# A change to a kernel

A Trainium2 kernel in raw Bass. Each change is traced through the code before it is run; then its result is given, and at the end why.

## The inputs

From the reference program:

~~~python
D_MODEL = 1024
BATCH = 1
SEQ = 256
DEPTH = 1
HEAD_DIM = 64
DA_HEADS = 4
DA_QK = DA_HEADS * 2 * HEAD_DIM
DA_V = DA_HEADS * 2 * HEAD_DIM
NA_HEADS = 8
NA_W = NA_HEADS * HEAD_DIM
GRID_W = 64
NA_ROWS = 8
NA_COLS = 16
Q_BLOCK = 128
D_FF = int(math.ceil(8 * D_MODEL / 3 / 256) * 256)
IN_COLS = 2 * DA_QK + DA_V + 3 * NA_W + 2 * D_MODEL
EPS = 1e-6
NEG = -1e30
MLA_HEADS = 8
MLA_NOPE_DIM = 64
MLA_ROPE_DIM = 32
MLA_QK_DIM = MLA_NOPE_DIM + MLA_ROPE_DIM
MLA_V_DIM = 64
MLA_WIDTH = MLA_HEADS * MLA_V_DIM
MLA_Q_RANK = 384
MLA_KV_RANK = 256
ROPE_THETA = 10000.0
GLA_HEADS = 4
GLA_DV = D_MODEL // 2
GLA_DK = GLA_DV // 2
GLA_HEAD_K = GLA_DK // GLA_HEADS
GLA_HEAD_V = GLA_DV // GLA_HEADS
GLA_GATE_RANK = 16
GLA_GATE_TAU = 16.0
GLA_CHUNK = 64
D_FF_2 = -(-8 * D_MODEL // (3 * 256)) * 256
NORM_EPS = 1e-6
IN_SIZES = (MLA_Q_RANK, MLA_KV_RANK, MLA_ROPE_DIM,
            GLA_DK, GLA_DK, GLA_DV, GLA_GATE_RANK, GLA_DV,
            D_MODEL, D_MODEL)
def setup_inputs(seed=0):
    out = dict(first_inputs(seed))
    for name, value in second_inputs(seed + 1).items():
        if name != "x":
            out[name + "_2"] = value
    return out
def setup_inputs(seed=0):
    import zlib
    import numpy as np
    out = dict(_drawn_inputs(seed))
    spreads = {}
    factors = {'subln_w': 3.056,
     'rpb': 2.714,
     'post_mix_w': 2.982,
     'pre_ffn_w': 3.124,
     'post_ffn_w': 4.538,
     'ln_mix_2': 6.456,
     'mla_norm_cq_2': 8.0,
     'mla_norm_ckv_2': 8.0,
     'gla_b_gate_2': 6.942,
     'gla_norm_2': 8.0,
     'ln_ffn_2': 16.566,
     'final_norm_2': 8.075}
    for name, (base, spread) in spreads.items():
        noise = np.random.default_rng([zlib.crc32(name.encode()), seed]).standard_normal(out[name].shape)
        drawn = base * np.exp(spread * noise) if base else spread * noise
        out[name] = __import__('jax').numpy.asarray(drawn.astype(out[name].dtype))
    for name, factor in factors.items():
        out[name] = (out[name] * factor).astype(out[name].dtype)
    return out
~~~

## The kernel

This version passes the check below. Parts that the changes do not touch are left out, as marked.

~~~python
import math
from contextlib import ExitStack
import concourse.bass as bass
from concourse import mybir
F32 = mybir.dt.float32
F32R = mybir.dt.float32r
BF16 = mybir.dt.bfloat16
I32 = mybir.dt.int32
U32 = mybir.dt.uint32
ALU = mybir.AluOpType
ACT = mybir.ActivationFunctionType
AX = mybir.AxisListType
P = 128
SEQ = 256
TOKS = SEQ // P
D = 1024
KD = D // P
D_FF = 2816
KF = D_FF // P
EPS = 1e-6
FAR = 1e30
BIG = 3e38
DA_HEADS, NA_HEADS, HD = 4, 8, 64
GRID, NA_ROWS, NA_COLS = 64, 8, 16
RPB_ROW, RPB_HEAD = 2 * NA_COLS - 1, (2 * NA_ROWS - 1) * (2 * NA_COLS - 1)
RPB_SPAN = 5 * RPB_ROW + GRID
MLA_H, NOPE, ROPE, MLA_QK, MLA_V = 8, 64, 32, 96, 64
Q_RANK, KV_RANK = 384, 256
GLA_H, GLA_DK, GLA_DV, GLA_CHUNK = 4, 64, 128, 64
LEVELS = (32, 16, 8, 4, 2, 1)
GAIN_COLS = {"pre_mix_w": (0, 8), "pre_ffn_w": (8, 8), "ln_mix_2": (16, 8), "ln_ffn_2": (24, 8),
             "mla_norm_cq_2": (32, 3), "mla_norm_ckv_2": (35, 2), "subln_w": (37, 1), "gla_norm_2": (38, 1)}
N_GAIN = 39
RING = 9
TILED = ("na", "mla")
PIECES = (slice(0, 512), slice(512, 768), slice(768, 1024))
SUPER = [
# ... lines 38 to 63 left out
SC = {s[0]: s for s in SUPER}
# ... lines 65 to 78 left out
PER = {"up5": 2, "up25": 2, "gla_qk": 2}
def banks(name):
    if name in ("up5", "up25"):
        return ((512, 0),)
    return ((384, 0), (304, 384)) if name == "latent" else tuple((p[2], p[3]) for p in SC[name][3])
FIRST, UNITS = {}, []
# ... lines 85 to 87 left out
def unit_of(name, kt):
    return FIRST[name] + kt // PER.get(name, 1)
def last_strip(name, kt):
    return (kt + 1) % PER.get(name, 1) == 0
def width_of(name):
    return sum(p[2] for p in SC[name][3])
def strips(u):
    name, kt = UNITS[u]
    w = width_of(name)
    return [(kt + j, j * w, w) for j in range(PER.get(name, 1))]
def loads(u):
    name, kt = UNITS[u]
    out = []
    for m, c, w, d in sorted(SC[name][3], key=lambda p: p[3]):
        if out and out[-1][0] == m and out[-1][2] + out[-1][3] == c:
            out[-1][3] += w
        else:
            out.append([m, kt, c, w, d])
    return out
def timeline(last=None):
    out = []
    def do(*step):
        return ("do",) + step
# ... lines 111 to 123 left out
    def run(name, sizes, after={}, halves=False):
        first, n = 0, SC[name][2]
        for size in sizes:
            for t in range(TOKS):
                kts = range(first, first + size)
                if halves and t == TOKS - 1 and first + size == n:
                    for b in range(3):
                        out.extend(("mm", name, t, kt, b) for kt in kts)
                        out.append(("take_half", name, t, b))
                    continue
                for kt in kts:
                    out.append(("mm", name, t, kt, None))
                    out.extend(after.get((t, kt), ()))
                if first + size == n:
                    out.append(("take", name, t))
            first += size
    def ffn(up, down, tag, nxt):
        def two_strips(j):
            return [do("ffn_turn", f"{up}{i}", t) for i in (j - 2, j - 1) for t in range(TOKS)]
        run(f"{up}0", [4, 4], {(0, 1): [do("stats", tag, 0)], (0, 2): [do("norm_turn", tag, 1)],
                               (1, 0): [do("stats", tag, 1)]})
        for j in range(1, 6):
            run(f"{up}{j}", [4, 4], {(1, 0): two_strips(j)} if j % 2 == 0 else {})
        after = {(1, 0): two_strips(6)}
        if up == "up":
            after[0, 5] = [do("rope_args")]
            after[0, 7] = [do("rope")]
            after[0, 9] = [do("masks")]
        if nxt:
            after[1, KF - 3] = [do("norm_turn", nxt, 0)]
        run(down, [4, 4, 4, 5, 5], after, halves=nxt is None)
# ... lines 155 to 184 left out
    FIRST_OF = ("share", "q_b_turn", "k_b_turn", "pv", "da_out", "heads_out", "pair", "turn_p", "combine", "score",
# ... lines 186 to 241 left out
def program(nc, known, last, ins, out):
    marks, counts, sems = {}, {}, {}
    steps = timeline(last)
    ctx = ExitStack()
    with ctx:
        def tick(name, key=None, by=1):
            if name not in sems:
                sems[name] = ctx.enter_context(nc.semaphore(name))
            counts[name] = counts.get(name, 0) + by
            marks[name, key] = counts[name]
            return sems[name], by
        def at(name, key=None):
            if name not in sems:
                sems[name] = ctx.enter_context(nc.semaphore(name))
            return sems[name], known.get((name, key), 1) if known else 1
        def last_of(name):
            return sems[name], counts[name]
        def sb(name, shape, dtype=F32, scope=ctx):
            return scope.enter_context(nc.sbuf_tensor(name, shape, dtype))
        hi = sb("weights_high", [P, RING, 1024], F32R)
        with ExitStack() as s:
            raw = sb("weights_raw", [P, RING, 1024], F32, s)
        lo = sb("weights_low", [P, RING, 1024], F32R)
        row = sb("row", [P, TOKS, D])
        hT = [sb("h_high", [P, KD, SEQ], F32R), sb("h_low", [P, KD, SEQ], F32R)]
        yT = [sb("y_high", [P, KD, SEQ], F32R), sb("y_low", [P, KD, SEQ], F32R)]
        gain = sb("gain", [P, D])
        ident = sb("ident", [P, P])
        stats = sb("stats", [P, 256])
        causal = sb("causal", [P, SEQ])
        upto = sb("sum_up_to", [P, P])
        after = sb("sum_after", [P, P])
        lmask = sb("level_mask", [P, 7, GLA_CHUNK])
        gcol = sb("gain_columns", [P, N_GAIN])
        grow = sb("gain_rows", [N_GAIN, P])
        half = sb("minus_half", [P, 4])
        lam = sb("lambda", [P, 4])
# ... lines 279 to 286 left out
        def sb1(name, shape, dtype=F32):
            return sb(name, shape, dtype, att1)
# ... lines 289 to 303 left out
        with ExitStack() as s:
# ... lines 305 to 312 left out
            ED = sb("level_decay", [P, 2, SEQ], F32, s)
            QE = sb("level_decay_2", [P, 2, SEQ], F32, s)
            gz, EDs = QE, (ED, QE, gl)
            AC = sb("gla_attn_parts", [P, 2, 4, GLA_CHUNK], F32, s)
            AT = sb("gla_attn_T", [P, TOKS, 2, 2, 2, GLA_CHUNK], F32, s)
            ST = sb("gla_states", [P, 3, 2, GLA_DV], F32, s)
        with ExitStack() as s:
            gb2 = sb("gates_b2", [P, TOKS, D], F32, s)
            q0T, k0T = (sb(f"{n}_latent_first", [MLA_QK, MLA_H, P], F32, s) for n in "qk")
            q1T = [sb(f"q_latent_{part}", [MLA_QK, MLA_H, P], F32R, s) for part in ("high", "low")]
            kmT = [sb(f"k_latent_{part}", [MLA_QK, MLA_H, SEQ], F32R, s) for part in ("high", "low")]
            PT2 = sb("probs_T_2", [P, 2, 512], F32, s)
        with ExitStack() as s:
            fT = [sb("f_high", [P, KF - KD, SEQ], F32R, s), sb("f_low", [P, KF - KD, SEQ], F32R, s)]
            fe = sb("silu_tmp", [P, 2, TOKS, 512], F32, s)
        with ExitStack() as s:
            sb("three_groups", [P, 11264], F32, s)
            ga2 = sb("gates_a2", [P, TOKS, D], F32, s)
            sil = sb("silu_og_probs_2", [P, TOKS, 512], F32, s)
            T2 = sil
            klr = sb("k_rope_gate_lr", [P, TOKS, ROPE + 16], F32, s)
            kr = klr[:, :, 0:ROPE].rearrange("p t (a d) -> p t a d", a=2)
            lrT = sb("gate_lr_T", [80, P], F32, s)
            ktm = sb("k_latent", [P, TOKS, MLA_H, MLA_QK], F32, s)
            vm = sb("v_latent", [P, TOKS, 512], F32, s)
            rt = sb("rope_tmp", [P, 2, MLA_H, 2, 16], F32, s)
            ob2 = sb("heads_2", [P, TOKS, 512], F32, s)
            gb_w = sb("gla_bias_bc", [P, 256], F32, s)
            wg2 = sb("gla_gate2", [80, 256], F32, s)
        acc = ctx.enter_context(nc.psum_tensor("acc", [P, 4, 512], F32))
        aux = [ctx.enter_context(nc.psum_tensor(f"aux{i}", [P, 512], F32)) for i in range(4)]
        def acc_of(t):
            return acc[:, 2 * t:2 * t + 2, :]
        free_col = [0]
        cols = {}
        def stat(key, n=1):
            if key not in cols:
                cols[key] = free_col[0]
                free_col[0] += n
                assert free_col[0] <= 256
            return stats[:, cols[key]:cols[key] + n]
        def operand(name, kt):
            if name in ("branch_a", "mla_o"):
                return yT, kt
            if name in ("branch_b", "gla_o"):
                return yT, 4 + kt
            if name == "uq":
                return yT, kt
            if name == "ukv":
                return yT, 3 + kt
            if name in ("down", "down2"):
                return (yT, kt) if kt < KD else (fT, kt - KD)
            return hT, kt
        OPERAND_READY = {"qk_a": "mix", "branch_a": "y_da", "branch_b": "y_na", "out": "merged", "up0": "ffn",
                         "latent": "mix2", "uq": "latent", "ukv": "latent", "gla_o": "y_gla", "mla_o": "y_mla",
                         "out2": "merged2", "up20": "ffn2"}
        TURN_READY = {"ffn": ("residual", "out"), "mix2": ("residual", "down"), "ffn2": ("residual", "out2")}
# ... lines 370 to 397 left out
        def ahead_of(i, early=0.0):
            n = used_before[i]
            while n < n_units and due[n] <= when[i] + early:
                n += 1
            return n
        names = [s_[0] for s_ in SUPER if FIRST[s_[0]] < n_units]
        def slot_free(u):
            name, kt = UNITS[u]
            return ("mm_done", (name, TOKS - 1)) if kt + PER.get(name, 1) == SC[name][2] else ("weights_used", u)
        def att_q(kind, hb, i, part=0):
            qt, n = divmod(i, 4)
            s_ = slice(qt * P, qt * P + P)
            if kind == "mla":
                return (q1T[part] if qt else q0T)[:, 2 * n + hb, :]
            return (qaT if kind == "da" else qbT)[part][hb * HD:hb * HD + HD, n, s_]
        def att_k(kind, hb, i, part=0):
            qt, n = divmod(i, 4)
            if kind == "mla":
                return (kmT[part] if qt else k0T)[:, 2 * n + hb, :]
            return (kaT if kind == "da" else kbT)[part][hb * HD:hb * HD + HD, n, :]
        def att_keys(kind, i):
            return (i // 4 + 1) * P if kind == "mla" else SEQ
        def paired(kind, i):
            return kind == "mla" and i < 4
        def first_col(kind, i, hb):
            return 256 * (i % 2) + 128 * hb if paired(kind, i) else 256 * hb
# ... lines 424 to 459 left out
        def scores(kind, i, hb):
            if kind == "mla":
                c = first_col(kind, i, hb)
                return aux[bank_of[kind, i]][:, c:c + att_keys(kind, i)]
            return aux[bank_of[kind, i - i % 2 + hb]][:, i % 2 * 256:i % 2 * 256 + SEQ]
# ... lines 465 to 470 left out
            def load_x(t, c, n):
                sp.dma_start(x[:, t, c:c + n], dram["x"][0, t * P:(t + 1) * P, c:c + n])\
                    .then_inc(*tick(f"x_loaded{t}_{c}", None, 16))
            def bc(ap, n=P):
                return ap.to_broadcast([n, ap.shape[-1]]) if ap.shape[0] == 1 else ap
            def load_small(dst, src, key):
                sp.dma_start(dst, src).then_inc(*tick("small_loaded", key, 16))
# ... lines 478 to 541 left out
        def _(act):
            split = [0]
            def advance(n):
                while split[0] < min(n, n_units):
# ... lines 546 to 557 left out
                    for kt, d, w in strips(u):
                        g = gain_col(UNITS[u][0], kt)
                        if g is not None:
                            act.wait_ge(*at("gains", int(g >= KD)))
                        nc.scalar.activation(hi[:, u % RING, d:d + w], raw[:, u % RING, d:d + w], ACT.Copy,
                                             scale=1.0 if g is None else gcol[:, g:g + 1])\
                            .then_inc(*tick("high_ready", (u, kt)))
                    split[0] += 1
            def turned_high(key, bank, n, dst, kt0, t, scale=1.0):
                act.wait_ge(*at("turned", key))
                nc.scalar.activation(dst[0][:, kt0:kt0 + n, t * P:(t + 1) * P],
                                     aux[bank][:, 0:n * P].rearrange("p (k s) -> p k s", k=n), ACT.Copy,
                                     scale=scale).then_inc(*tick("turned_high", key))
            def sum_squares(src, junk, key):
                nc.scalar.activation(junk, src, ACT.Square, accum_out=stat(("ss", key))).then_inc(
                    *tick("sumsq", key))
            def pre_norm(tag, t):
                sum_squares(x[:, t, :], row[:, t, :], (tag, t))
            def scaled(key, t):
                act.wait_ge(*at("rstd", (key, t)))
                return stat(("rstd", (key, t)))
            def take(name, t):
# ... lines 580 to 585 left out
                elif name in ("v_a_q_b", "k_b_v_b"):
                    act.wait_ge(*at("turned", ("qk_a", t, 1) if name == "v_a_q_b" else ("q_b", t)))
                    nc.scalar.activation(row[:, t, 0:512], a1 if name == "v_a_q_b" else a0, ACT.Copy,
                                         scale=scaled("mix", t)).then_inc(*tick("acc_act", (name, t)))
# ... lines 590 to 596 left out
                    nc.scalar.activation(g.rearrange("p (b c) -> p b c", b=2), acc_of(t), ACT.Tanh,
                                         scale=stat(("half", ("mix2", t)))).then_inc(*tick("acc_act", (name, t)))
                elif name in ("out", "down"):
                    junk = fe[:, 0, t, :].bitcast(BF16)
                    sum_squares(acc_of(t), junk.rearrange("p (b c) -> p b c", b=2), ("post_" + name, t))
                elif name.startswith("up"):
                    w = SC[name][3][0][2]
                    j = int(name[-1])
                    if j > 1:
                        act.wait_ge(*at("turned", (name[:-1] + str(j - 2), t)))
                    tag = "ffn2" if len(name) == 4 else "ffn"
                    act.wait_ge(*at("half", (tag, t)))
                    nc.scalar.activation(fe[:, j % 2, t, 0:w], a0[:, 0:w], ACT.Tanh, scale=stat(("half", (tag, t))))\
                        .then_inc(*tick("act", ("ffn_tanh", name, t)))
                elif name == "latent":
                    act.wait_ge(*at("acc_vec", ("latent", t)))
                    junk = ob2[:, t, :].bitcast(BF16)
                    for key, c in (("cq", slice(0, Q_RANK)), ("ckv", slice(Q_RANK, Q_RANK + KV_RANK))):
                        sum_squares(row[:, t, c], junk[:, c], (key, t))
# ... lines 616 to 622 left out
                elif name == "uq":
                    act.wait_ge(*at("turned", ("latent", t, 1)))
                    act.wait_ge(*at("minus_cq", t))
                    nc.scalar.activation(row[:, t, 0:768].rearrange("p (b c) -> p b c", b=2),
# ... lines 627 to 634 left out
                elif name == "down2":
                    act.wait_ge(*at("residual", (name, t, 1)))
                    sum_squares(x[:, t, :], row[:, TOKS - 1, :], ("final", t))
                    act.wait_ge(*at("vec", ("final_gained", "first")))
                    nc.scalar.activation(row[:, t, :], row[:, t, :], ACT.Copy, scale=scaled("final", t))\
                        .then_inc(*tick("normed_first"))
            def take_half(name, t, b):
                c = PIECES[b]
                if b < 2:
                    act.wait_ge(*at("residual", (name, t, b)))
                    sum_squares(x[:, t, c], fe[:, 0, b, 0:c.stop - c.start], ("final", t, b))
                else:
                    act.wait_ge(*at("vec", ("final_gained", b)))
                    nc.scalar.activation(row[:, t, 640:D], row[:, t, 640:D], ACT.Copy,
                                         scale=scaled("final", t)).then_inc(*tick("normed_right"))
                    act.wait_ge(*at("normed_right"))
                    act.dma_start(out[0, t * P:(t + 1) * P, 640:D], row[:, t, 640:D])\
                        .then_inc(*tick("stored_right", None, 16))
            GAIN = {"ffn": ("down", "post_ffn_w"), "mix2": ("final", "final_norm_2")}
            def step(kind, *a):
# ... lines 655 to 679 left out
                elif kind == "qk_a_turn":
                    t, = a
                    act.wait_ge(*at("turned", ("qk_a", t, 1)))
                    nc.scalar.activation(kaT[0][:, :, t * P:(t + 1) * P],
                                         aux[2 * t + 1][:, :].rearrange("p (k s) -> p k s", k=4), ACT.Copy)\
                        .then_inc(*tick("turned_out", ("k_a", t)))
                elif kind == "q_b_turn":
                    t, = a
                    act.wait_ge(*at("turned", ("q_b", t)))
                    nc.scalar.activation(qbT[0][:, :, t * P:(t + 1) * P],
                                         aux[bank_of["q_b", t]][:, :].rearrange("p (k s) -> p k s", k=4),
                                         ACT.Copy, scale=-HD ** -0.5).then_inc(*tick("turned_out", ("q_b", t)))
                elif kind == "k_b_turn":
                    t, = a
                    act.wait_ge(*at("turned", ("k_b", t)))
                    nc.scalar.activation(kbT[0][:, :, t * P:(t + 1) * P],
                                         aux[bank_of["k_b", t]][:, :].rearrange("p (k s) -> p k s", k=4), ACT.Copy)\
                        .then_inc(*tick("turned_out", ("k_b", t)))
                elif kind == "score":
                    kind, i = a
                    n = att_keys(kind, i)
                    T = probs[kind]
# ... lines 702 to 708 left out
                elif kind == "turn_p" and paired(a[0], a[1]):
                    kind, i = a
                    if i % 2 == 0:
                        marks["turned_out", ("p", kind, i)] = counts["turned_out"] + 1
                        return
                    act.wait_ge(*at("turned", ("p", kind, i)))
                    if i >= 2:
                        act.wait_ge(*at("pv_done", (kind, i - 2)))
# ... lines 717 to 720 left out
                elif kind == "turn_p":
                    kind, i = a
                    act.wait_ge(*at("turned", ("p", kind, i)))
                    if i >= 2:
                        act.wait_ge(*at("pv_done", (kind, i - 2)))
# ... lines 726 to 731 left out
                elif kind == "da_out":
# ... lines 733 to 735 left out
                    nc.scalar.activation(row[:, qt, 512 + n * P:512 + n * P + P], aux[bank_of["da", i]][:, 0:P],
                                         ACT.Copy).then_inc(*tick("act", ("da_out", i)))
                    if i >= 2:
                        act.wait_ge(*at("sumsq", ("da_head", i - 2)))
# ... lines 740 to 745 left out
                elif kind == "heads_out" and a[0] in TILED:
                    kind, i = a
                    qt, n = divmod(i, 4)
                    if paired(kind, i):
# ... lines 750 to 753 left out
                        nc.scalar.activation(yT[0][:, n - 1:n + 1, qt * P:(qt + 1) * P],
                                             aux[bank_of[kind, i]][:, 0:2 * P].rearrange("p (k s) -> p k s", k=2),
                                             ACT.Copy).then_inc(*tick("turned_high", ("heads", kind, i)))
                        return
                    act.wait_ge(*at("pv_done", (kind, i)))
                    nc.scalar.activation(yT[0][:, {"na": 4, "mla": 0}[kind] + n, qt * P:(qt + 1) * P],
                                         aux[bank_of[kind, i]][:, 0:P], ACT.Copy)\
                        .then_inc(*tick("turned_high", ("heads", kind, i)))
                elif kind == "turn_y":
                    kind, t = a
                    turned_high(("y", kind, t), bank_of["y", kind, t], 4, yT, {"da": 0, "na": 4, "mla": 0, "gla": 4}[kind], t)
                elif kind == "ffn_turn":
                    name, t = a
                    j = int(name[-1])
                    n = SC[name][3][0][2] // P
                    f = (yT, 4 * j) if j < 2 else (fT, 4 * j - KD)
                    turned_high((name, t), (2 * j + t) % 4, n, f[0], f[1], t)
                elif kind == "latent_turn":
                    t, = a
                    turned_high(("latent", t, 0), 2 * t, 4, yT, 0, t)
                    turned_high(("latent", t, 1), 2 * t + 1, 1, yT, 4, t)
                elif kind == "gla_qk_turn":
                    t, = a
                    act.wait_ge(*at("turned", ("gla_qk", t)))
                    for T, c, s in ((gqT, 0, GLA_DK ** -0.5), (gkT, 256, 1.0)):
                        i = nc.scalar.activation(T[:, :, t * P:(t + 1) * P],
# ... lines 780 to 782 left out
                elif kind == "gate_lr_turn":
                    t, = a
                    act.wait_ge(*at("turned", ("lr", t)))
                    nc.scalar.activation(lrT[64 * t:64 * t + 16, :], aux[2 - t][0:16, 0:P], ACT.Copy)\
                        .then_inc(*tick("turned_out", ("lr", t)))
# ... lines 788 to 811 left out
                elif kind == "attn_blocks":
                    act.wait_ge(*at("vec", ("level", len(LEVELS) - 1)))
                    for c in range(2):
                        s = slice(c * 64, c * 64 + 64)
                        for hb in range(2):
                            nc.scalar.activation(AT[s, :, :, hb, c, :].rearrange("p t f i -> p (t f) i"),
                                                 AC[s, hb, :, :], ACT.Copy).then_inc(*tick("act", "attn_blocks"))
                elif kind == "gla_output":
                    t, = a
                    act.wait_ge(*at("gla_done", ("out", t)))
                    for hb in range(2):
                        nc.scalar.activation(ob2[:, t, :].rearrange("p (f h e) -> p f h e", f=2, h=2)[:, :, hb, :],
                                             aux[bank_of["out", t, hb]][:, 0:2 * P].rearrange("p (f e) -> p f e", f=2),
                                             ACT.Copy).then_inc(*tick("act", ("gla_raw", t)))
                    act.wait_ge(*at("act", ("gla_raw", t)))
                    nc.scalar.activation(gqk[:, t, :], ob2[:, t, :], ACT.Square)\
                        .then_inc(*tick("act", ("gla_sq", t)))
                elif kind == "mla_turn":
                    t, = a
                    for b in range(4):
                        act.wait_ge(*at("turned", ("mla", t, b)))
                        heads = slice(4 * (b % 2), 4 * (b % 2) + 4)
                        first = (k0T if b > 1 else q0T)[:, heads, :]
                        dst = (kmT[0][:, heads, P:SEQ] if b > 1 else q1T[0][:, heads, :]) if t else first
                        nc.scalar.activation(dst,
                                             aux[b][0:MLA_QK, :].rearrange("p (k s) -> p k s", k=4), ACT.Copy)\
                            .then_inc(*tick("turned_high" if t else "turned_out", ("mla", t, b)))
                elif kind == "mla_split":
                    act.wait_ge(*at("turned_out", ("mla", 0, 3)))
                    for h in range(2):
                        heads = slice(4 * h, 4 * h + 4)
                        nc.scalar.activation(kmT[0][:, heads, 0:P], k0T[:, heads, :], ACT.Copy)\
                            .then_inc(*tick("turned_high", ("mla_first", h)))
            def load_gains(name):
                c, n = GAIN_COLS[name]
                src = ins[name].rearrange("a (n p) -> (a n) p", p=P)
                act.dma_start(grow[c:c + n, :], src).then_inc(
                    *tick("first_gain" if c == 0 else "gain_rows", None, 16))
# ... lines 850 to 873 left out
        def _(pe):
# ... lines 875 to 877 left out
            def operand_key(tag, t):
                if tag.startswith("y_"):
                    return ("y", tag[2:], t)
                return (tag, t, 1)
            def fill(n):
                for _ in range(n):
                    nc.tensor.transpose(aux[2][:, 0:P], ident[:, :], ident[:, :])
            def fill_zeros(n):
                for _ in range(n):
                    nc.tensor.matmul(aux[2][:, 0:P], row[:, 0, 0:P], row[:, 0, 0:P], start=True, stop=True)
            def into(bank):
                if bank in reader:
                    pe.wait_ge(*at(*reader[bank]))
            def turn(key, bank, tiles, read):
                into(bank)
                for n, src in enumerate(tiles):
                    w = src.shape[-1]
                    i = nc.tensor.transpose(aux[bank][0:w, n * P:(n + 1) * P], src, ident[:, :])
                i.then_inc(*tick("turned", key))
                reader[bank] = read
            def slices(ap, n):
                return [ap[:, k * P:(k + 1) * P] for k in range(n)]
            ACC_READ = {"qk_a": ("acc_act",), "v_a_q_b": ("acc_act", "acc_vec"), "k_b_v_b": ("acc_act", "acc_vec"),
                        "gate_a2": ("acc_act",), "gate_b2": ("acc_act",), "gla_qk": ("acc_act",),
                        "uq": ("acc_act",), "ukv": ("acc_act", "acc_vec")}
            NORMED = ("mix", "merged", "ffn", "mix2", "merged2", "ffn2")
            def first_products():
                def passes(t, lhs, w):
                    for b in range(2):
                        c = slice(512 * b, 512 * b + 512)
                        if t == 0 and lhs is hT[0]:
                            pe.wait_ge(*at("high_ready" if w is hi else "low_ready", (0, 0) if b else "left"))
                        i = nc.tensor.matmul(acc[:, 2 * t + b, :], lhs[:, 0, t * P:(t + 1) * P], w[:, 0, c],
                                             start=(lhs is hT[0] and w is hi), stop=False)
                    return i
# ... lines 913 to 917 left out
                passes(0, hT[0], lo)
                pe.wait_ge(*at("turned_high", ("x", 1, 0)))
                passes(1, hT[0], hi)
                passes(1, hT[0], lo)
                pe.wait_ge(*at("turned_low", ("x", 1, 0)))
                passes(1, hT[1], hi).then_inc(*tick("weights_used", 0))
            def product(name, t, kt, half_):
# ... lines 925 to 930 left out
                if kt == 0:
                    for s in acc_reader.get(t, ()):
                        pe.wait_ge(*at(*s))
                    if tag in NORMED:
                        pe.wait_ge(*at("turned_high", (tag, t, 0)))
                        late_low = ("turned_low", (tag, t, 0))
                    elif tag:
                        pe.wait_ge(*at("turned_low", operand_key(tag, t)))
                if (name, kt) == ("qk_a", 2):
                    pe.wait_ge(*at("turned_low", ("x", t, 1)))
                if kt == 4 and tag in NORMED:
                    pe.wait_ge(*at("turned_low", (tag, t, 1)))
                if name in ("down", "down2") and kt % 4 == 0:
                    pe.wait_ge(*at("turned_low", (name.replace("down", "up") + str(kt // 4), t)))
                if t == 0:
                    pe.wait_ge(*at("high_ready", (u, kt) if u else "left"))
                (xh, xl), k0 = operand(name, kt)
                sl = slice(t * P, (t + 1) * P)
                if late_low and name != "qk_a":
                    passes = ((xh, hi), (xh, lo), (xl, hi))
                else:
                    passes = ((xh, hi), (xl, hi), (xh, lo))
                for n, (lhs, w) in enumerate(passes):
# ... lines 954 to 988 left out
            def step(kind, *a):
# ... lines 990 to 1066 left out
                elif kind == "turn_p":
                    kind, i = a
                    T = probs[kind]
# ... lines 1070 to 1081 left out
                    if wait_pair:
                        marks["turned", ("p", kind, i)] = counts["turned"] + 1
                        return
                    m.then_inc(*tick("turned", ("p", kind, i)))
                    reader[bank] = ("turned_out", ("p", kind, i))
                elif kind == "pv":
# ... lines 1088 to 1120 left out
                        return
                    reader[bank] = ("turned_low", ("heads", kind, i))
                elif kind == "turn_y":
                    kind, t = a
                    src = {"gla": ob2[:, t, :], "mla": ob2[:, t, :], "da": ob1[:, t, :],
                           "na": row[:, t, 512:1024]}[kind]
                    pe.wait_ge(*at("vec", ("y", kind, t)))
                    turn(("y", kind, t), bank_of["y", kind, t], slices(src, 4), ("turned_low", ("y", kind, t)))
                elif kind == "ffn_turn":
                    name, t = a
                    pe.wait_ge(*at("acc_vec", (name, t)))
                    j = int(name[-1])
                    turn((name, t), (2 * j + t) % 4, slices(fe[:, j % 2, t, :], SC[name][3][0][2] // P),
                         ("turned_low", (name, t)))
                elif kind == "latent_turn":
                    t, = a
                    pe.wait_ge(*at("acc_vec", ("latent", t)))
                    turn(("latent", t, 0), 2 * t, slices(row[:, t, 0:512], 4), ("turned_low", ("latent", t, 0)))
                    turn(("latent", t, 1), 2 * t + 1, slices(row[:, t, 512:640], 1), ("turned_low", ("latent", t, 1)))
                elif kind == "gla_qk_turn":
                    t, = a
                    pe.wait_ge(*at("acc_act", ("gla_qk", t)))
                    turn(("gla_qk", t), 2 + t, slices(gqk[:, t, :], 4), ("turned_out", ("gla_qk", t)))
# ... lines 1144 to 1193 left out
                elif kind == "gla_state":
                    pe.wait_ge(*at("vec", "kdec"))
                    into(2)
                    into(3)
                    pe.wait_ge(*at("acc_vec", ("gla_v_og", 1)))
                    for c, b, col in ((0, 2, 0), (2, 2, 256), (1, 3, 0)):
                        r = slice((c % 2) * 64, (c % 2) * 64 + 64)
# ... lines 1201 to 1244 left out
            fill_zeros(7)
            pe.wait_ge(*at("pool", "ident"))
            pe.wait_ge(*at("first_gain"))
            nc.tensor.transpose(aux[3][:, 0:KD], grow[0:KD, :], ident[0:KD, 0:KD]).then_inc(*tick("gains_turned", 0))
            reader[3] = ("gains", 0)
            for st in steps:
# ... lines 1251 to 1258 left out
        def _(dve):
# ... lines 1260 to 1282 left out
            def then(i):
                i.then_inc(*tick("vec_chain"))
                dve.wait_ge(*last_of("vec_chain"))
            def signal(i, name, key, wait=False):
                i.then_inc(*tick(name, key))
                if wait:
                    dve.wait_ge(*last_of(name))
            def turned_low(key, bank, n, dst, kt0, t, scale=1.0):
                dve.wait_ge(*at("turned_high", key))
                s = slice(t * P, (t + 1) * P)
                nc.vector.scalar_tensor_tensor(dst[1][:, kt0:kt0 + n, s],
                                               aux[bank][:, 0:n * P].rearrange("p (k s) -> p k s", k=n), scale,
                                               dst[0][:, kt0:kt0 + n, s].bitcast(F32), ALU.mult, ALU.subtract)\
                    .then_inc(*tick("turned_low", key))
            def first_strips(k, bank, key):
                high, low = (part[:, k:k + 2, 0:P] for part in hT)
                src = aux[bank][:, 0:2 * P].rearrange("p (k s) -> p k s", k=2)
                dve.wait_ge(*at("turned", key))
                signal(nc.vector.tensor_copy(high, src), "turned_high_vec", key, True)
                nc.vector.tensor_tensor(low, src, high.bitcast(F32), ALU.subtract).then_inc(*tick("turned_low", key))
            def scaled(key, t):
                dve.wait_ge(*at("rstd", (key, t)))
                return stat(("rstd", (key, t)))
            def bcast(ap, n):
                return ap.rearrange("p (k o) -> p k o", o=1).to_broadcast([P, ap.shape[1], n])
            def residual(name, t, c, b):
                src = aux[0][:, 0:256] if b == 2 else acc[:, 2 * t + b, :]
                signal(nc.vector.tensor_tensor(x[:, t, c], src, x[:, t, c], ALU.add), "residual", (name, t, b))
# ... lines 1311 to 1408 left out
                    signal(nc.vector.scalar_tensor_tensor(s, s, 1.0, a1, ALU.add, ALU.mult), "acc_vec", (name, t))
# ... lines 1410 to 1420 left out
            def step(kind, *a):
# ... lines 1422 to 1464 left out
                elif kind == "qk_a_turn":
                    t, = a
                    dve.wait_ge(*at("turned", ("qk_a", t, 0)))
                    s = slice(t * P, (t + 1) * P)
                    signal(nc.vector.tensor_tensor(
# ... lines 1470 to 1489 left out
                elif kind == "score":
                    kind, i = a
                    qt, n = divmod(i, 4)
                    T = probs[kind]
# ... lines 1494 to 1500 left out
                    if i >= 2:
                        dve.wait_ge(*at("turned", ("p", kind, i - 2)))
                    elif kind == "na":
                        dve.wait_ge(*at("turned", ("p", "da", 6 + i)))
                    for hb in range(2):
                        if kind == "da":
# ... lines 1507 to 1517 left out
                elif kind == "combine":
                    i, = a
                    T = T1[:, i % 2, :]
# ... lines 1521 to 1537 left out
                elif kind == "share":
# ... lines 1539 to 1541 left out
                    T = probs[kind][:, i % 2, :]
# ... lines 1543 to 1549 left out
                elif kind == "heads_out" and a[0] in TILED:
                    kind, i = a
                    qt, n = divmod(i, 4)
                    if paired(kind, i):
                        if i % 2 == 0:
                            return
                        s = slice(qt * P, (qt + 1) * P)
                        dve.wait_ge(*at("turned_high", ("heads", kind, i)))
                        nc.vector.tensor_tensor(yT[1][:, n - 1:n + 1, s], aux[bank_of[kind, i]][:, 0:2 * P]
                                                .rearrange("p (k s) -> p k s", k=2),
# ... lines 1560 to 1563 left out
                        return
                    dve.wait_ge(*at("turned_high", ("heads", kind, i)))
                    k, s = {"na": 4, "mla": 0}[kind] + n, slice(qt * P, (qt + 1) * P)
                    nc.vector.tensor_tensor(yT[1][:, k, s], aux[bank_of[kind, i]][:, 0:P], yT[0][:, k, s].bitcast(F32),
                                            ALU.subtract).then_inc(*tick("turned_low", ("heads", kind, i)))
                    if n == 3:
                        marks["turned_low", ("y", kind, qt)] = counts["turned_low"]
                elif kind == "turn_y":
                    kind, t = a
                    turned_low(("y", kind, t), bank_of["y", kind, t], 4, yT, {"da": 0, "na": 4, "mla": 0, "gla": 4}[kind], t)
                elif kind == "ffn_turn":
                    name, t = a
                    j = int(name[-1])
                    n = SC[name][3][0][2] // P
                    f = (yT, 4 * j) if j < 2 else (fT, 4 * j - KD)
                    turned_low((name, t), (2 * j + t) % 4, n, f[0], f[1], t)
                elif kind == "latent_turn":
                    t, = a
                    turned_low(("latent", t, 0), 2 * t, 4, yT, 0, t)
                    turned_low(("latent", t, 1), 2 * t + 1, 1, yT, 4, t)
                elif kind == "rope_k":
                    dve.wait_ge(*at("acc_vec", ("latent", TOKS - 1)))
                    r = rt[:, 0, 0:4, :, :].rearrange("p (n t) a d -> p n t a d", n=2)
                    then(nc.vector.tensor_tensor(r[:, 0, :, :, :], kr[:, :, :, :], cos2[:, :, :, :], ALU.mult))
                    then(nc.vector.tensor_tensor(r[:, 1, :, 0, :], kr[:, :, 1, :], sin[:, :, :], ALU.mult))
# ... lines 1589 to 1591 left out
                elif kind == "rotate":
# ... lines 1593 to 1598 left out
                    A = rt[:, 0, :, :, :].rearrange("p h a d -> p h (a d)")
                    B = rt[:, 1, :, :, :].rearrange("p h a d -> p h (a d)")
# ... lines 1601 to 1699 left out
                elif kind == "mla_split":
                    for b in range(4):
                        heads = slice(4 * (b % 2), 4 * (b % 2) + 4)
                        src = aux[b][0:MLA_QK, :].rearrange("p (k s) -> p k s", k=4)
                        high, low = (part[:, heads, P:SEQ] if b > 1 else part[:, heads, :]
                                     for part in (kmT if b > 1 else q1T))
                        dve.wait_ge(*at("turned_high", ("mla", 1, b)))
                        nc.vector.tensor_tensor(low, src, high.bitcast(F32), ALU.subtract)\
                            .then_inc(*tick("turned_low", ("mla", 1, b)))
                    for h in range(2):
                        heads = slice(4 * h, 4 * h + 4)
                        high, low = (part[:, heads, 0:P] for part in kmT)
                        dve.wait_ge(*at("turned_high", ("mla_first", h)))
                        nc.vector.tensor_tensor(low, k0T[:, heads, :], high.bitcast(F32), ALU.subtract)\
                            .then_inc(*tick("turned_low", ("mla_first", h)))
# ... lines 1715 to 1765 left out
            def then(i):
                i.then_inc(*tick("pool_chain"))
                pool.wait_ge(*last_of("pool_chain"))
            def done(i, name, key):
                i.then_inc(*tick(name, key))
                pool.wait_ge(*last_of(name))
            def rstd(sem, key, n, width=1):
                pool.wait_ge(*at(sem, key))
                ms = stat(("ms", key), width)
                then(g.tensor_scalar(ms, stat(("ss", key), width), 1.0 / n, EPS, ALU.mult, ALU.add))
                done(g.tensor_tensor(stat(("rstd", key), width), ms, half[:, 0:width], ALU.pow), "rstd", key)
            def halves(key, square):
                r, h = stat(("rstd", key)), stat(("half", key))
                done(g.tensor_scalar(h, r, 0.5, 0.0, ALU.mult, ALU.add), "half", key)
                if square:
                    done(g.tensor_tensor(stat(("half_square", key)), h, r, ALU.mult), "half_square", key)
            def latent_rstd(key, n):
                t = key[1]
                pool.wait_ge(*at("sumsq", key))
                ms, ev = stat(("ms", key)), stat(("eps", ("mix2", t)))
                then(g.tensor_scalar(ms, stat(("ss", key)), 1.0 / n, 0.0, ALU.mult, ALU.add))
                then(g.tensor_tensor(ms, ms, ev, ALU.add))
                done(g.tensor_tensor(stat(("rstd", key)), ms, half[:, 0:1], ALU.pow), "rstd", key)
                if key[0] == "cq":
                    done(g.tensor_scalar(stat(("minus", key)), stat(("rstd", key)), -1.0, 0.0, ALU.mult, ALU.add),
                         "minus_cq", t)
            def take(name, t):
                if name in ("out", "down"):
                    rstd("sumsq", ("post_" + name, t), D)
                elif name == "latent":
                    latent_rstd(("cq", t), Q_RANK)
                    latent_rstd(("ckv", t), KV_RANK)
                elif name == "down2":
                    rstd("sumsq", ("final", t), D)
            def take_half(name, t, b):
                key = ("final", t)
                if b < 2:
                    pool.wait_ge(*at("sumsq", ("final", t, b)))
                    part = stat(("part", key))
                    done(g.tensor_scalar(part, stat(("ss", ("final", t, b))), 1.0 / D, part if b else EPS,
                                         ALU.mult, ALU.add), "half_mean", t)
                else:
                    pool.wait_ge(*at("sumsq_vec", key))
                    done(g.tensor_tensor(stat(("rstd", key)), stat(("ms", key)), half[:, 0:1], ALU.pow), "rstd", key)
# ... lines 1810 to 1895 left out
_INS = ['x', 'pre_mix_w', 'w_in', 'b_gate', 'lambda_q1', 'lambda_k1', 'lambda_q2', 'lambda_k2', 'subln_w', 'rpb',
# ... lines 1897 to 1900 left out
LAST = 2
def kernel(**inputs):
# ... lines 1903 to 1907 left out
    for _ in range(2):
        nc = _bacc.Bacc("TRN2", target_bir_lowering=False, num_devices=1)
        arrays, args = {}, {}
        for name in _INS:
# ... lines 1912 to 1916 left out
            args[name] = nc.dram_tensor(f"in_{name}_dram", a.shape, _mybir.dt.from_np(a.dtype),
                                        kind="ExternalInput").ap()
        out = nc.dram_tensor("out_0_dram", (1, SEQ, D), _mybir.dt.float32, kind="ExternalOutput").ap()
# ... lines 1920 to 1923 left out
~~~

## The check

Each version is built for the chip and then run in the instruction-level simulator with its race detector on. The run must end, and the outputs must be finite and agree with the reference within bounds. A version can fail by a data race, a semaphore race, a deadlock, NaN or inf, wrong values, a read of memory that it has not written, or a refusal by the build. The simulator fills memory that was never written with NaN and refuses most reads of bytes that still belong to an earlier tile.

## Change 1, to the kernel above

~~~diff
--- before.py
+++ after.py
@@ -139,7 +139,7 @@
             first += size
     def ffn(up, down, tag, nxt):
         def two_strips(j):
-            return [do("ffn_turn", f"{up}{i}", t) for i in (j - 2, j - 1) for t in range(TOKS)]
+            return [do("ffn_turn", up, j - 2)]
         run(f"{up}0", [4, 4], {(0, 1): [do("stats", tag, 0)], (0, 2): [do("norm_turn", tag, 1)],
                                (1, 0): [do("stats", tag, 1)]})
         for j in range(1, 6):
@@ -340,7 +340,17 @@
             gb_w = sb("gla_bias_bc", [P, 256], F32, s)
             wg2 = sb("gla_gate2", [80, 256], F32, s)
         acc = ctx.enter_context(nc.psum_tensor("acc", [P, 4, 512], F32))
-        aux = [ctx.enter_context(nc.psum_tensor(f"aux{i}", [P, 512], F32)) for i in range(4)]
+        aux_banks = ctx.enter_context(nc.psum_tensor("aux", [P, 4, 512], F32))
+        aux = [aux_banks[:, i, :] for i in range(4)]
+        ROWS = 64
+        def turned_strip(name):
+            j, n = int(name[-1]), SC[name][3][0][2] // P
+            first, c = (2 * (j % 2), 0)
+            f, k0 = (yT, 4 * j) if j < 2 else (fT, 4 * j - KD)
+            w = n * TOKS * ROWS
+            src = aux_banks[:, first:first + P // ROWS, c:c + w].rearrange("p g (k s) -> p k g s", s=ROWS)
+            high, low = (part[:, k0:k0 + n, :].rearrange("p k (t g s) -> p (k t) g s", t=TOKS, s=ROWS) for part in f)
+            return first, c, n, src, high, low
         def acc_of(t):
             return acc[:, 2 * t:2 * t + 2, :]
         free_col = [0]
@@ -603,7 +613,7 @@
                     w = SC[name][3][0][2]
                     j = int(name[-1])
                     if j > 1:
-                        act.wait_ge(*at("turned", (name[:-1] + str(j - 2), t)))
+                        act.wait_ge(*at("turned", name[:-1] + str(j - 2)))
                     tag = "ffn2" if len(name) == 4 else "ffn"
                     act.wait_ge(*at("half", (tag, t)))
                     nc.scalar.activation(fe[:, j % 2, t, 0:w], a0[:, 0:w], ACT.Tanh, scale=stat(("half", (tag, t))))\
@@ -763,11 +773,11 @@
                     kind, t = a
                     turned_high(("y", kind, t), bank_of["y", kind, t], 4, yT, {"da": 0, "na": 4, "mla": 0, "gla": 4}[kind], t)
                 elif kind == "ffn_turn":
-                    name, t = a
-                    j = int(name[-1])
-                    n = SC[name][3][0][2] // P
-                    f = (yT, 4 * j) if j < 2 else (fT, 4 * j - KD)
-                    turned_high((name, t), (2 * j + t) % 4, n, f[0], f[1], t)
+                    up, j = a
+                    for name in (f"{up}{j}", f"{up}{j + 1}"):
+                        _, _, _, src, high, _ = turned_strip(name)
+                        act.wait_ge(*at("turned", name))
+                        nc.scalar.activation(high, src, ACT.Copy).then_inc(*tick("turned_high", name))
                 elif kind == "latent_turn":
                     t, = a
                     turned_high(("latent", t, 0), 2 * t, 4, yT, 0, t)
@@ -941,7 +951,7 @@
                 if kt == 4 and tag in NORMED:
                     pe.wait_ge(*at("turned_low", (tag, t, 1)))
                 if name in ("down", "down2") and kt % 4 == 0:
-                    pe.wait_ge(*at("turned_low", (name.replace("down", "up") + str(kt // 4), t)))
+                    pe.wait_ge(*at("turned_low", name.replace("down", "up") + str(kt // 4)))
                 if t == 0:
                     pe.wait_ge(*at("high_ready", (u, kt) if u else "left"))
                 (xh, xl), k0 = operand(name, kt)
@@ -1127,11 +1137,22 @@
                     pe.wait_ge(*at("vec", ("y", kind, t)))
                     turn(("y", kind, t), bank_of["y", kind, t], slices(src, 4), ("turned_low", ("y", kind, t)))
                 elif kind == "ffn_turn":
-                    name, t = a
-                    pe.wait_ge(*at("acc_vec", (name, t)))
-                    j = int(name[-1])
-                    turn((name, t), (2 * j + t) % 4, slices(fe[:, j % 2, t, :], SC[name][3][0][2] // P),
-                         ("turned_low", (name, t)))
+                    up, j = a
+                    for name in (f"{up}{j}", f"{up}{j + 1}"):
+                        first, c, n, _, _, _ = turned_strip(name)
+                        pe.wait_ge(*at("acc_vec", (name, TOKS - 1)))
+                        for g in range(P // ROWS):
+                            into(first + g)
+                        for k in range(n):
+                            for t in range(TOKS):
+                                for g in range(P // ROWS):
+                                    r = slice(g * ROWS, (g + 1) * ROWS)
+                                    d = c + (k * TOKS + t) * ROWS
+                                    i = nc.tensor.transpose(aux[first + g][:, d:d + ROWS],
+                                                            fe[r, int(name[-1]) % 2, t, k * P:(k + 1) * P], ident[r, r])
+                        i.then_inc(*tick("turned", name))
+                        for g in range(P // ROWS):
+                            reader[first + g] = ("turned_low", name)
                 elif kind == "latent_turn":
                     t, = a
                     pe.wait_ge(*at("acc_vec", ("latent", t)))
@@ -1572,11 +1593,12 @@
                     kind, t = a
                     turned_low(("y", kind, t), bank_of["y", kind, t], 4, yT, {"da": 0, "na": 4, "mla": 0, "gla": 4}[kind], t)
                 elif kind == "ffn_turn":
-                    name, t = a
-                    j = int(name[-1])
-                    n = SC[name][3][0][2] // P
-                    f = (yT, 4 * j) if j < 2 else (fT, 4 * j - KD)
-                    turned_low((name, t), (2 * j + t) % 4, n, f[0], f[1], t)
+                    up, j = a
+                    for name in (f"{up}{j}", f"{up}{j + 1}"):
+                        _, _, _, src, high, low = turned_strip(name)
+                        dve.wait_ge(*at("turned_high", name))
+                        nc.vector.tensor_tensor(low, src, high.bitcast(F32), ALU.subtract)\
+                            .then_inc(*tick("turned_low", name))
                 elif kind == "latent_turn":
                     t, = a
                     turned_low(("latent", t, 0), 2 * t, 4, yT, 0, t)
~~~

### Trace

1. The diff, hunk by hunk.
- `two_strips` now emits one step `("ffn_turn", up, j - 2)` in place of four `(name, t)` steps.
- PSUM: four `aux{i}` tensors become one `aux_banks [P, 4, 512]`, with `aux[i]` a slice of it. `turned_strip(name)` gives the first bank, column, chunk count, a two-bank source view, and high and low views of yT or fT.
- ACT tanh take: the wait moves from key `(upX, t)` of `turned` to key `upX`.
- ACT `ffn_turn`: one copy per strip, two strips per step.
- PE `product`: the down wait uses key `up{kt//4}` of `turned_low`.
- PE `ffn_turn`: 64-row transposes into banks `first + g`.
- DVE `ffn_turn`: `scalar_tensor_tensor` becomes `tensor_tensor` subtract on the new views.

2. Does each strip get turned exactly once? `j % 2 == 0` gives j=2 (strips 0, 1) and j=4 (2, 3); `two_strips(6)` in down gives 4, 5. The bodies loop over `up{j}` and `up{j + 1}`, so all six strips are covered. For the second block `up` is "up2", giving "up20" to "up25", which never equals "up2" of the first block. The keys do not collide.

3. PSUM space. Previously 4 banks in acc plus 4 single banks; now 4 plus 4 in one tensor, 16 KiB per partition in both. `aux_banks[:, i, :]` is a [128, 512] view whose later slicing, such as `aux[2 - t][0:16, 0:P]`, yields the same addresses relative to bank i. Row length is one 2 KiB bank, so `aux[i]` lies in one bank if the tensor starts on a bank, and the full 16 KiB use leaves it no other start.

4. PE writes, strip up0: j=0, n=4, first=0, c=0. First trip k=0, t=0: g=0 reads `fe[0:64, 0, 0, 0:128]` with `ident[0:64, 0:64]` and writes bank 0 columns 0:64 on 128 partitions. g=1 reads rows 64:128 with `ident[64:128, 64:128]`, a diagonal block and hence an identity, and writes bank 1 columns 0:64. Middle k=2, t=1: d=(4+1)*64=320. Last k=3, t=1: d=448, ending at 512. That fills the bank exactly. Strip up5: n=2, first=2, last d=192, end 256. In, out and identity are all fp32, and operands start at partition 0 or 64 together, a legal row tile. The form [K rows, 128] with a KxK identity is already used by the gains transpose.

5. Do two row tiles write one bank at once? By the PSUM page of the Trainium skill, different row tiles must not write the same bank together. Row tile 0 writes only `aux[first]` and row tile 64 only `aux[first + 1]`. Strip up1 uses banks 2 and 3 in the same arrangement. The earlier 128-row users of these banks are behind `into(first + g)`, which waits for their last reader. Accumulating products go to acc banks. That closes the question, and it explains the two-bank layout.

6. One increment sits on the last transpose only (`i.then_inc(*tick("turned", name))`, a g=1 tile). Could the last g=0 tile still be in flight? The Trainium skill's TensorE page says that matmuls on different tiles complete in program order and that a single increment on the last is sound. Both banks are therefore written when `turned` rises.

7. Source view against destination. `aux_banks[:, first:first+2, 0:512]` becomes p, k'=8 (step 64), g=2 (step 512), s=64. Destination `part[:, k0:k0+4, :]` of [4, 256] becomes (k t)=8 with step 128, g step 64, s step 1; k step 256 equals 2 times t step 128, so the merge is valid. Element k'=5, g=1, s=3 in PSUM is chunk 2, token block 1, row 67: token 195. In the destination it is 5*128+64+3=707=2*256+195. They agree. For up5 the counts are 4, 2, 64 on both sides and k0=12 with n=2 ends at 14=KF-KD. For up1 k0=4 ends at 8=KD; for up2 fT starts at 0.

8. Legality of the reads. There are three free dims on the PSUM side, and the destination has matching shape. Both engines may read PSUM, and one instruction may span banks; the tanh over `acc_of(t)` already does. DVE has one PSUM input and one SBUF input, both from partition 0, and writes SBUF. `high.bitcast(F32)` keeps element size. Subtract gives src minus high, the same value as the old src*1.0 minus high.

9. Who wrote fe before the transposes? PE waits `acc_vec` key `(name, TOKS - 1)`. DVE signals t=0 before t=1 on one counting semaphore, so t=0's value is included. For the step at up2 (1,0), `take(up1, 1)` is already behind it in the timeline. For strips 4, 5 the step sits at down (1,0), after both takes of up5. No wait on a later event arises.

10. Overwriting fe. Tanh of up2 for t=0 writes slot 0 after `at("turned", "up0")`. The PE step is emitted at (1,0) of up2's first group, while `take(up2, 0)` follows kt 7 of t=0, so the increment is issued before the wait is needed. up3 needs up1, from the same step. up4 needs up2, turned at up4 (1,0); up5 needs up3. For the second block "up22"[:-1]+"0" is "up20". Down's sum of squares uses slot 0 as junk; ACT has by then passed `at("turned", "up4")` in its own `ffn_turn`. The removed per-t waits are all covered by later, stronger ones.

11. Bank reuse between engines. ACT reads banks 0, 1 for up0 after `turned`; DVE reads them after `at("turned_high", name)`. Meanwhile PE writes 2, 3 and ACT then reads 2, 3: other banks. Strip up2 returns to 0, 1 behind `into`, whose reader is ("turned_low", "up0") on both. up3 does the same on 2, 3. Later `norm_turn` users meet readers keyed "up4" and "up5", which are ticked.

12. Down waits: kt=0, 4, 8, 12, 16, 20 map to up0 through up5. Groups 4,4,4,5,5 put kt 16 in the fourth group's end, after the step at (1,0) that turns up4 and up5. "down2" becomes "up2" plus the digit. At kt=0, t=0 only up0 is needed, turned in up2. No cycle: the up4 transposes need only up5's and up4's acc_vec and turned_low of up2 and up3.

13. Could the first write to yT hit an unfinished reader? Earlier products reading yT precede the transposes on PE, which finishes in order, and ACT writes after `turned`; DVE writes low after ACT's high. This covers the same bytes as the old per-t ordering.

14. Is any old key left? `at` returns a default of 1 for an unknown key, which would silently weaken a wait. Every printed `(name, t)` use of `turned`, `turned_high` and `turned_low` for up strips is replaced; `acc_vec` keeps its tuple key and its writer still ticks it. Parts of take, product, timeline and step are left out, so an unseen use, or an unseen call of `fill` on aux[2], cannot be checked. The banks used per strip parity, {0,1} and {2,3}, are the same as before.

15. Weighing. Index mapping, bank separation by row tile, completion order and all renamed waits hold. The riskiest new access is the pair of 64-row transposes running side by side; `aux[first + g]` sends them to separate banks, and the last increment covers both. The remaining doubt is an unseen stale key or a builder limit on the four-dim view. The forecast is a pass.

Verdict before the run: it passes the check (chance of passing: 84 in 100).

### Result

The version passed the check. It also gave the right result on a Trainium2 chip.

## Why change 1 passed

A near version read memory that it had not written, or went out of bounds:

~~~text
RuntimeError: Attempt to read data for sbuf tensor ident_as_f32r (id: 15) accessed memory that's potentially conflicting with
  - ident (line 260, 
~~~

From that version to this one (the hunks that bear on the fault; 5 others are left out):

~~~diff
--- before.py
+++ after.py
@@ -267,6 +267,4 @@
         yT = [sb("y_high", [P, KD, SEQ], F32R), sb("y_low", [P, KD, SEQ], F32R)]
         gain = sb("gain", [P, D])
-        with ExitStack() as s:
-            ident_r = sb("ident_as_f32r", [P, P], F32R, s)
         ident = sb("ident", [P, P])
         stats = sb("stats", [P, 256])
@@ -327,6 +325,4 @@
         with ExitStack() as s:
             fT = [sb("f_high", [P, KF - KD, SEQ], F32R, s), sb("f_low", [P, KF - KD, SEQ], F32R, s)]
-            with ExitStack() as s2:
-                fe_r = sb("silu_as_f32r", [P, 2, TOKS, 512], F32R, s2)
             fe = sb("silu_tmp", [P, 2, TOKS, 512], F32, s)
         with ExitStack() as s:
@@ -345,5 +341,15 @@
             wg2 = sb("gla_gate2", [80, 256], F32, s)
         acc = ctx.enter_context(nc.psum_tensor("acc", [P, 4, 512], F32))
-        aux = [ctx.enter_context(nc.psum_tensor(f"aux{i}", [P, 512], F32)) for i in range(4)]
+        aux_banks = ctx.enter_context(nc.psum_tensor("aux", [P, 4, 512], F32))
+        aux = [aux_banks[:, i, :] for i in range(4)]
+        ROWS = 64
+        def turned_strip(name):
+            j, n = int(name[-1]), SC[name][3][0][2] // P
+            first, c = (2 * (j % 2), 0)
+            f, k0 = (yT, 4 * j) if j < 2 else (fT, 4 * j - KD)
+            w = n * TOKS * ROWS
+            src = aux_banks[:, first:first + P // ROWS, c:c + w].rearrange("p g (k s) -> p k g s", s=ROWS)
+            high, low = (part[:, k0:k0 + n, :].rearrange("p k (t g s) -> p (k t) g s", t=TOKS, s=ROWS) for part in f)
+            return first, c, n, src, high, low
         def acc_of(t):
             return acc[:, 2 * t:2 * t + 2, :]
@@ -1132,13 +1138,20 @@
                     turn(("y", kind, t), bank_of["y", kind, t], slices(src, 4), ("turned_low", ("y", kind, t)))
                 elif kind == "ffn_turn":
-                    name, t = a
-                    pe.wait_ge(*at("acc_vec", (name, t)))
-                    j = int(name[-1])
-                    into((2 * j + t) % 4)
-                    for n in range(SC[name][3][0][2] // P):
-                        i = nc.tensor.transpose(aux[(2 * j + t) % 4][:, n * P:(n + 1) * P].bitcast(F32R),
-                                                fe_r[:, j % 2, t, n * P:(n + 1) * P], ident_r[:, :])
-                    i.then_inc(*tick("turned", (name, t)))
-                    reader[(2 * j + t) % 4] = ("turned_low", (name, t))
+                    up, j = a
+                    for name in (f"{up}{j}", f"{up}{j + 1}"):
+                        first, c, n, _, _, _ = turned_strip(name)
+                        pe.wait_ge(*at("acc_vec", (name, TOKS - 1)))
+                        for g in range(P // ROWS):
+                            into(first + g)
+                        for k in range(n):
+                            for t in range(TOKS):
+                                for g in range(P // ROWS):
+                                    r = slice(g * ROWS, (g + 1) * ROWS)
+                                    d = c + (k * TOKS + t) * ROWS
+                                    i = nc.tensor.transpose(aux[first + g][:, d:d + ROWS],
+                                                            fe[r, int(name[-1]) % 2, t, k * P:(k + 1) * P], ident[r, r])
+                        i.then_inc(*tick("turned", name))
+                        for g in range(P // ROWS):
+                            reader[first + g] = ("turned_low", name)
                 elif kind == "latent_turn":
                     t, = a
~~~

The place most easily broken is the PE `ffn_turn` branch, where new transposes pick operands, banks and views. It now reads `fe[r, int(name[-1]) % 2, t, k * P:(k + 1) * P]` and `ident[r, r]`. Those are the names under which the data is produced: `fe` by the tanh and the Vector product behind `at("acc_vec", (name, TOKS - 1))`, and `ident` behind `pe.wait_ge(*at("pool", "ident"))`.

The near version read `fe_r` and `ident_r`. `ident_r` was allocated in a stack that closed before `ident` was allocated, so `ident` took over its bytes, and no printed line writes `ident_r`. The message names exactly that pair: a read of `ident_as_f32r` conflicting with `ident`. The deciding rule comes from the message and the check: the simulator refuses most reads of bytes that another tensor wrote, when they are made through a name that did not write them. `fe_r` has the same form, but the message does not name it.

The second risk is two row tiles writing one PSUM bank, which the Trainium skill's PSUM page forbids. `aux[first + g]` sends rows 0:64 and rows 64:128 to different banks, and the TensorE page's program-order completion of matmuls makes the single increment on the last transpose enough. The source and destination views agree for every strip.

The trace in hindsight. Steps 4 to 7 decided it: diagonal identity block, one bank per row tile, one sound increment, matching views. Step 5 has a false statement: "Accumulating products go to acc banks." The printed `src = aux[0][:, 0:256] if b == 2` shows that the last piece of a halved product lands in aux[0]. It does no harm: those products start at kt 17, after the kt 16 wait for strip 4's `turned_low`. The other recounted numbers (320, 448, 192, 707, token 195, k0=12) hold. The trace follows the writer of `fe` but does not name the wait for `ident`. Step 14 names left-out uses of old keys and of `fill`; the passes settle that these break neither the simulator check nor the chip run, as they do the builder doubt about the view.

To carry over. When transposes are split into row tiles, check that each row tile has its own PSUM bank, or that a wait or an explicit drain stands between two that share one, and that the identity is read under the name that was written, not through an earlier tensor whose bytes were handed on.
